# A change to a kernel

A Trainium2 kernel in raw Bass. Each change is traced through the code before it is run; then its result is given, and at the end why.

## The inputs

From the reference program:

~~~python
D_MODEL = 1024
BATCH = 1
SEQ = 256
DEPTH = 2
GRID_W = 64
N_MIXERS = 4
GROUP_WIDTH = D_MODEL // N_MIXERS
HEAD_DIM = 64
Q_BLOCK = 128
EPS = 1e-6
NA_HEADS = GROUP_WIDTH // HEAD_DIM
NA_WIN_ROWS = 8
NA_WIN_COLS = 16
DIFF_HEADS = GROUP_WIDTH // HEAD_DIM
DIFF_QK_DIM = HEAD_DIM // 2
DIFF_V_DIM = HEAD_DIM
GQA_HEADS = GROUP_WIDTH // HEAD_DIM
GQA_KV_HEADS = GQA_HEADS // 2
ROPE_THETA = 10000.0
MLA_HEADS = GROUP_WIDTH // HEAD_DIM
MLA_Q_LORA = GROUP_WIDTH
MLA_KV_LORA = GROUP_WIDTH // 2
MLA_NOPE_DIM = HEAD_DIM
MLA_ROPE_DIM = HEAD_DIM // 2
MLA_V_DIM = HEAD_DIM
D_FF = -(-8 * D_MODEL // (3 * 256)) * 256
IN_SIZES = (
    NA_HEADS * HEAD_DIM, NA_HEADS * HEAD_DIM, NA_HEADS * HEAD_DIM,
    DIFF_HEADS * 2 * DIFF_QK_DIM, DIFF_HEADS * 2 * DIFF_QK_DIM, DIFF_HEADS * DIFF_V_DIM,
    GQA_HEADS * HEAD_DIM, GQA_KV_HEADS * HEAD_DIM, GQA_KV_HEADS * HEAD_DIM,
    MLA_Q_LORA, MLA_KV_LORA, MLA_ROPE_DIM,
)
IN_WIDTH = sum(IN_SIZES)
A_HEADS = 8
TOP_K = 2
def setup_inputs(seed=0):
    out = dict(first_inputs(seed))
    for name, value in second_inputs(seed + 1).items():
        if name != "x":
            out[name + "_2"] = value
    return out
def setup_inputs(seed=0):
    import zlib
    import numpy as np
    out = dict(_drawn_inputs(seed))
    spreads = {}
    factors = {'gqa_q_norm': 4.39,
     'gqa_k_norm': 4.736,
     'mla_q_norm': 3.702,
     'ev_ckv_gain_2': 8.0,
     'ev_sinks_2': 64.0,
     'od_pe_k_2': 22.618,
     'od_pe_v_2': 4.062}
    for name, (base, spread) in spreads.items():
        noise = np.random.default_rng([zlib.crc32(name.encode()), seed]).standard_normal(out[name].shape)
        drawn = base * np.exp(spread * noise) if base else spread * noise
        out[name] = jnp.asarray(drawn.astype(out[name].dtype))
    for name, factor in factors.items():
        out[name] = (out[name] * factor).astype(out[name].dtype)
    return out
~~~

## The kernel

This version passes the check below. Parts that the changes do not touch are left out, as marked.

~~~python
import math
from contextlib import ExitStack, contextmanager
import numpy as np
import concourse.bass as bass
from concourse import mybir
F32 = mybir.dt.float32
U32 = mybir.dt.uint32
I32 = mybir.dt.int32
ALU = mybir.AluOpType
ACT = mybir.ActivationFunctionType
AX = mybir.AxisListType.X
P = 128
D = 1024
S = 256
T = S // P
# ... lines 16 to 21 left out
EPS, LN_EPS = 1e-6, 1e-5
# ... lines 23 to 29 left out
D_EXP = 3584
EXPERTS = 8
# ... lines 32 to 38 left out
WIDE = 1792
QUARTER = WIDE // 4
ROWS_OF = WIDE // P
WIDE_SLOT = 2 * WIDE
WIDE_SLOTS = 9
BODY = 1
TILE = 32
TILES = (3, 2, 3, 2, 3, 2, 3, 2)
RANKED = (3, 0, 4, 1, 5, 2, 6)
CAPS = tuple(TILE * n for n in TILES)
MANY, FEW = max(CAPS), min(CAPS)
# ... lines 50 to 53 left out
NEAR = 2 * ROWS - 1
# ... lines 55 to 73 left out
    after = np.where(apart >= 0, f(0), f(NEG))
# ... lines 75 to 94 left out
        self.count, self.last = {}, None
        self.turn = None
        self.ring = {r: 0 for r in RINGS}
    def tick(self, sem, *keys, by=1):
        self.count[sem.name] = self.count.get(sem.name, 0) + by
        self.last = (sem, self.count[sem.name])
        self.mark(*keys)
        return sem, by
# ... lines 103 to 110 left out
    def of(self, key, before=False):
        known = self.book["known"].get(key)
        if known is None:
            assert self.book["first"] or key[0] == "done", key
            return self.landed, 16
        name, value, loop = known[0].name, known[1], known[2]
        sem = self.book["sems"][name]
        step = self.book["step"].get((loop, name), 0)
        if self.turn and self.turn[0] == loop:
            value = value - (step if before else 0)
            assert value > 0, key
            return sem, self.turn[1] * step + value
        return sem, value + step * (LOOP_TURNS - 1)
    def own(self):
        sem, value = self.last or (self.landed, 16)
        if self.turn:
            return sem, self.turn[1] * self.book["step"].get((self.turn[0], sem.name), 0) + value
        return sem, value
# ... lines 129 to 143 left out
        for sem, value in self.count.items():
# ... lines 145 to 148 left out
        self.last = (self.last[0], self.count[self.last[0].name])
# ... lines 150 to 152 left out
def plan(a):
    stages, blocks, biases, vectors = [], [], [], []
    def block(src, p, k, c):
        blocks.append((src, p, k, c))
        return len(blocks) - 1
# ... lines 158 to 160 left out
        for c0 in range(first, width, 512):
# ... lines 162 to 172 left out
    def across(c, at, scale=1.0):
# ... lines 174 to 196 left out
        for c0 in range(0, width, 512):
# ... lines 198 to 212 left out
    before = norm("pre", vec=a["pre_mix_norm"][0])
# ... lines 214 to 281 left out
        before = norm("rms2", vec=a["post_mix_norm"][l], vec2=a["pre_ffn_norm"][l])
# ... lines 283 to 322 left out
    for asked, c0, c1, scale in ((latents, 0, 512, 1.0), (windowed, EV_Q, EV_Q + 512, HD ** -0.5)):
# ... lines 324 to 351 left out
    before, _ = cross(0, layer_norm(0, 0, early=True))
    stage("ffn", groups=dense(a["ff_w_gate_2"][0], a["ff_w_up_2"][0], a["ff_w_down_2"][0], D_FF), loose=True,
          turn=("X", before))
    before = layer_norm(0, 2)
# ... lines 356 to 390 left out
    before, attended = cross(1, layer_norm(1, 0, early=True))
# ... lines 392 to 394 left out
    steps = [{"m": m, "s": s} for m in range(EXPERTS) for s in range(D_EXP // WIDE)]
    downs = {}
    def columns_in(q, key, name):
        m, s = steps[q]["m"], steps[q]["s"]
        steps[q][key] = [block((name, m, slice(k, k + 2), slice(WIDE * s, WIDE * s + WIDE)), P, 2, WIDE)
# ... lines 400 to 412 stand in the diff
    groups = [ffn(a["moe_w_gate_2"][0, u // 2], a["moe_w_up_2"][0, u // 2], a["moe_w_down_2"][0, u // 2], D_EXP)
# ... lines 414 to 417 left out
    for kind, args in stages:
        if kind == "attend":
# ... lines 420 to 427 left out
            for m in range(len(args["preps"])):
                first = min(n for n, u in enumerate(units) if m in u["needs"])
                args["prep_at"].setdefault(args["preps"][m].get("at", max(first - 2, -1)), []).append(m)
    return stages, blocks, biases, vectors
def build(nc, a, out, book, cut=None):
    stages, blocks, biases, vectors = plan(a)
    if cut is not None:
        stages = stages[:cut] + [("store_x", {})]
# ... lines 436 to 439 left out
    memory_read = max([s["blocks"][0][0] for _, s in stages if s.get("lhs") == "memT"], default=None)
# ... lines 441 to 447 stand in the diff
        used_blocks |= {s[k] for k in ("uk", "uv") if k in s} | {b for k in ("w1", "w2") for b in s.get(k, ())}
    blocks = blocks[:max(used_blocks | {-1}) + 1]
# ... lines 450 to 452 left out
    with ExitStack() as ctx:
        def sb(name, shape, dt=F32):
            return ctx.enter_context(nc.sbuf_tensor(name, shape, dt))
# ... lines 456 to 458 left out
        def sem(name):
            book["sems"][name] = ctx.enter_context(nc.semaphore(name))
            return book["sems"][name]
        a_full, a_free, d_full, d_free, s_full, s_free, x_full, x_free = (
            sem(n) for n in ("a_full", "a_free", "d_full", "d_free", "s_full", "s_free", "x_full", "x_free"))
        filled = {"a": a_full, "d": d_full, "s": s_full, "x": x_full}
# ... lines 465 to 474 left out
        table_loaded, table_stored, line_stored, stored = (
            sem(n) for n in ("table_loaded", "table_stored", "line_stored", "stored"))
# ... lines 477 to 483 stand in the diff
        X = sb("X", [P, T, D])
        N = sb("N", [P, T, D])
# ... lines 486 to 491 left out
        O = sb("O", [P, T, D])
        PR = [sb("PR", [P, 2, T, S]), late[:, 6656:7680].rearrange("p (j t s) -> p j t s", j=2, t=T)]
# ... lines 494 to 496 left out
        ident = sb("ident", [P, P])
# ... lines 498 to 503 left out
        stat = sb("stat", [P, 64])
# ... lines 505 to 519 left out
        give = flat[:, 3200:3712].rearrange("p (b s) -> p b s", b=2)
        y_e = flat[:, 3712:4736]
        xg = hT[:, :, :].rearrange("p k s -> p (k s)").rearrange("p (b k s) -> p b k s", b=2, k=KD)
        slot_row = flat[:, 4736:4864]
        xs = [buf[:, 0:KD * SIDE].rearrange("p (k s) -> p k s", k=KD) for buf in (
            hT[:, :, :].rearrange("p k s -> p (k s)"), N[:, :, :].rearrange("p t c -> p (t c)"))]
        pick2 = flat[:, 2048:2048 + T * SIDE].rearrange("p (t s) -> p t s", t=T)
# ... lines 527 to 533 stand in the diff
        chosen = small[:, 32:48].rearrange("p (t e) -> p t e", t=T)
        load_f = small[:, 48:56]
# ... lines 536 to 541 left out
        earlier, every = QK[:, 0, 0, :], QK[:, 0, 1, :]
# ... lines 543 to 546 left out
        single, both, lower_sum, upper_sum = (PTf[:, 512 * i:512 * i + 512] for i in range(4))
# ... lines 548 to 581 left out
        KT = QK.rearrange("p a k n -> p (a k n)")[:, 0:512].rearrange("p (v g n) -> p v g n", v=2, g=2)
# ... lines 583 to 595 left out
        for n, (kind, args) in enumerate(stages):
# ... lines 597 to 606 left out
        for m, home in enumerate(bias_home):
# ... lines 608 to 629 left out
        def slot_view(n):
            _, p, k, c = blocks[n]
            i = slot_at(n)
            wide = first_slot <= n < past_slots
            home = room_of[:, WIDE_SLOT * i:WIDE_SLOT * (i + 1)] if wide else slots[:, i]
            return home[0:p, 0:k * c].rearrange("p (k c) -> p k c", k=k)
# ... lines 636 to 646 left out
        QI = NF[:, 0:1024]
        QT = QK.rearrange("p a k n -> p (a k n)")
# ... lines 649 to 655 stand in the diff
        def scattered_at(q):
            return [m for m in range(EXPERTS - 1) if turns_of_expert * (m + 1) + 1 == q]
        def gathered_at(q):
            return [g for g in range(1, EXPERTS // 2 + 1) if turns_of_expert * (2 * g - 1) - 1 == q]
        def ended_at(q):
            return q > 0 and q % turns_of_expert == 0
        def side(m):
            return (m + 1) // 2
        def sides(g):
            return [m for m in (2 * g - 1, 2 * g) if 0 <= m < EXPERTS]
        def columns_of(m):
            return slice(FEW, SIDE) if TILES[m] == 3 else slice(0, FEW)
# ... lines 668 to 680 left out
        block = ctx.enter_context(nc.Block())
        def bank(lane, r):
            n = lane.ring[r]
            lane.ring[r] += 1
            return ps[r, n % RINGS[r]], n
        def emptied(lane, r, n):
            return lane.back(("free", r), n - RINGS[r])
# ... lines 688 to 692 left out
        def _(sp):
# ... lines 694 to 710 left out
            for n in range(1, expert_stages[0]["first"] if expert_stages else len(blocks)):
                src = blocks[n][0]
                if isinstance(src, tuple):
                    name, m, ks, cs = src
                    if m and m not in expert_of:
                        sp.wait_ge(*lane.of(("ranked",)))
                        expert_of[m] = sp.value_load(loads[0:1, m - 1:m], min_val=1, max_val=EXPERTS - 1)
# ... lines 718 to 724 stand in the diff
                    sp.wait_ge(*lane.of(("lines",)))
                    for v, h0 in ((0, 0), (1, 8)):
                        sp.dma_start(line_d[v, h0:16, :, 0:384], lines[h0:16, v, 0:384].unsqueeze(1).broadcast_to(
                            [16 - h0, P, 384])).then_inc(*lane.tick(line_stored, ("line_stored",), by=16))
                if first_slot + WIDE_SLOTS <= n:
                    sp.wait_ge(*lane.of(("used", n - WIDE_SLOTS)))
# ... lines 731 to 755 left out
            for s in expert_stages:
                for n in range(s["first"] - WIDE_SLOTS, s["first"]):
                    sp.wait_ge(*lane.of(("used", n)))
                sp.wait_ge(*lane.of(("loads", 0)))
                start = dict(lane.count)
                n = sp.value_load(over, min_val=0, max_val=S)
                with sp.If(n > 0):
# ... lines 763 to 779 stand in the diff
            with nc.allow_non_contiguous_dma(reason="small tables"):
                pool.dma_start(ident[:, :], a["c_ident"]).then_inc(*lane.tick(ident_landed, ("ident",), by=16))
# ... lines 782 to 902 left out
        def _(pe):
            lane = Lane(book, "tensor", x_landed[0])
            state = {"group": 0, "pair": 0, "pass": 0, "e_group": 0}
            def slot(n):
                pe.wait_ge(*lane.of(("weights", n)))
                return slot_view(n)
# ... lines 909 to 1061 left out
                def values(u):
                    unit = units[u]
                    g, dv = unit["group"], unit["dv"]
                    if unit["first"]:
                        value_bank[stage_n, g] = bank(lane, "x")
                        pe.wait_ge(*emptied(lane, "x", value_bank[stage_n, g][1]))
                    b, n = value_bank[stage_n, g]
                    for j, job in enumerate(unit["jobs"]):
                        pe.wait_ge(*lane.of(("pt", stage_n, u, j)))
                        name, c = job["v"]
                        for t in range(T):
                            o = (t * groups[g]["slots"] + job["slot"]) * dv
                            kcs = [kc for kc, tt in turns(unit) if tt == t]
                            for kc in kcs:
                                last = pe.matmul(b[:, o:o + dv], PT[:, u % 2, j, turned_at[kc, t], :],
                                                 named[name][:, kc, c:c + dv], start=(kc == kcs[0]),
                                                 stop=(kc == kcs[-1]))
                    last.then_inc(*lane.tick(x_full, ("values", stage_n, u), *([("full", "x", n)] if unit["last"] else [])))
# ... lines 1080 to 1360 left out
            def gather(g):
                pe.wait_ge(*lane.of(("picked", g)))
                cut, parts = gather_cuts(g)
# ... lines 1364 to 1372 left out
            def turn_weights(g):
                pe.wait_ge(*lane.of(("weighed", g)))
# ... lines 1375 to 1383 stand in the diff
                pe.wait_ge(*lane.of(("y_e", m)))
                misc_bank["scatter", m] = [bank(lane, "s") for _ in range(2 * T)]
# ... lines 1386 to 1397 stand in the diff
                banks = wide_bank[w, q] = [(r, *bank(lane, r)) for r in rings[0:tiles]]
                for j, block_n in enumerate(steps_of[q][w]):
                    v = slot(block_n)
                    for k in (2 * j, 2 * j + 1):
                        for c, (r, b, n) in enumerate(banks):
                            if k == 0:
                                pe.wait_ge(*emptied(lane, r, n))
                            for i in range(4):
                                last = pe.matmul(b[TILE * i:TILE * i + TILE, 0:QUARTER], x[:, k, TILE * c:TILE * c + TILE],
                                                 v[:, k % 2, QUARTER * i:QUARTER * i + QUARTER], start=(k == 0),
                                                 stop=(k == KD - 1))
                            read = [("used", block_n)] if k % 2 and c == tiles - 1 else []
                            if k == KD - 1:
                                last.then_inc(*lane.tick(filled[r], ("full", r, n), *read))
                            elif read:
                                last.then_inc(*lane.tick(down_done, *read))
            def wide_down(q, downs):
# ... lines 1415 to 1421 left out
                products = []
                if TILES[m] == 3:
                    for row in range(0, ROWS_OF, 2):
                        for o in range(2):
                            products += [(0, j, c, row + o, half) for j, (c, half) in enumerate(((0, 0), (1, 0), (2, 0), (2, 1)))]
                        products += [(1, j, c, row + o, 1) for j, (c, o) in enumerate(((0, 0), (1, 0), (0, 1), (1, 1)))]
# ... lines 1428 to 1446 stand in the diff
                    elif read:
                        last.then_inc(*lane.tick(down_done, *read))
            def first_slots(steps, downs):
                for q in range(len(steps)):
# ... lines 1451 to 1453 left out
                    for done in scattered_at(q):
                        scatter(done)
                    for g in gathered_at(q):
# ... lines 1457 to 1467 stand in the diff
                state["pass"] += 1
# ... lines 1469 to 1528 left out
            for n, (kind, s) in enumerate(stages):
# ... lines 1530 to 1574 left out
                    first_slots(s["steps"], s["downs"])
                elif kind == "experts":
# ... lines 1577 to 1582 stand in the diff
                    with pe.Else():
                        pe.wait_ge(*before)
# ... lines 1585 to 1590 left out
        def _(act):
            lane = Lane(book, "scalar", x_landed[0])
            state = {"pair": 0, "root": 0, "pass": 0, "e_group": 0}
            def root():
                r = state["root"]
                state["root"] += 1
                act.wait_ge(*lane.of(("variance", r)))
                w = book["width"].get(r, 1)
                act.activation(stat[:, 0:w], stat[:, 0:w], ACT.Sqrt).then_inc(*lane.tick(act_order, ("root", r)))
# ... lines 1600 to 1743 left out
            def gathered(g):
                cut, parts = gather_cuts(g)
                w = cut.stop - cut.start
                for ks, (b, n) in zip(parts, misc_bank["gather", g]):
                    act.wait_ge(*lane.of(("full", "a", n)))
                    act.activation(xs[g % 2][:, ks[0]:ks[-1] + 1, cut], b[:, 0:len(ks) * w].rearrange(
                        "p (k s) -> p k s", k=len(ks)), ACT.Copy).then_inc(
                        *lane.tick(a_free, ("free", "a", n), *[("xg", m) for m in sides(g)]))
            def weights_turned(g):
                b, n = misc_bank["turn", g]
                act.wait_ge(*lane.of(("full", "a", n)))
# ... lines 1755 to 1768 stand in the diff
                    return
                b, n = bank(lane, "x")
                act.wait_ge(*lane.of(("full", "x", n)))
                if m >= 2:
                    act.wait_ge(*lane.of(("summed", m - 2)))
                act.activation(upper, b[64:P, :], ACT.Copy).then_inc(*lane.tick(act_order, ("upper", m)))
            def first_slots(steps, downs):
                for q in range(len(steps)):
# ... lines 1777 to 1783 left out
                        gathered(g)
                    for g in [0] if q == 0 else gathered_at(q):
# ... lines 1786 to 1793 stand in the diff
                state["pass"] += 1
                for k0 in (0, 4):
                    b, n = bank(lane, "a")
                    act.wait_ge(*lane.of(("full", "a", n)))
                    act.activation(xg[:, m % 2, k0:k0 + 4, :].rearrange("p k s -> p (k s)"), b[:, :], ACT.Copy).then_inc(
# ... lines 1799 to 1816 left out
            for n, (kind, s) in enumerate(stages):
# ... lines 1818 to 1835 left out
                elif kind == "norm":
# ... lines 1837 to 1844 stand in the diff
                elif kind == "ffn":
                    ffn(s, n)
                elif kind == "index_scores":
# ... lines 1848 to 1851 left out
                    act.activation(QT[0:HD, 0:S], b[0:HD, 0:S], ACT.Copy).then_inc(*lane.tick(act_order))
# ... lines 1853 to 1925 left out
                elif kind == "experts":
                    start, before = dict(lane.count), lane.own()
                    with act.If(state["tokens"] > 0):
# ... lines 1929 to 1934 stand in the diff
                            act.sem_inc(sem, count)
                leave(lane, n)
        @block.vector
        def _(dve):
            lane = Lane(book, "vector", x_landed[0])
            state = {"pair": 0, "root": 0, "group": 0, "pass": 0, "e_group": 0}
            def do(ins, *keys, sem=dve_order):
                ins.then_inc(*lane.tick(sem, *keys))
                dve.wait_ge(*lane.own())
            def post(ins, *keys, sem=dve_order):
                ins.then_inc(*lane.tick(sem, *keys))
            def start_root(width, source, scale, eps):
                r = state["root"]
                state["root"] += 1
                book["width"][r] = width
                do(dve.tensor_scalar(stat[:, 0:width], source, scale, eps, ALU.mult, ALU.add), ("variance", r))
                return r
            def end_root(width, r):
                dve.wait_ge(*lane.of(("root", r)))
                do(dve.reciprocal(stat[:, 0:width], stat[:, 0:width]))
# ... lines 1955 to 1960 left out
            def use_vec(m):
                dve.wait_ge(*lane.of(("vec", m)))
                return vec[:, m % VEC_SLOTS, :]
# ... lines 1964 to 1980 left out
                                do(dve.tensor_tensor(part, part, b[:, :], ALU.add), ("free", r, n), sem=emptying[r])
# ... lines 1982 to 1989 left out
                                 *([] if joint else [("free", r, n)]), ("vec_used", s["vec"]), sem=emptying[r])
# ... lines 1991 to 1997 left out
                           ("vec_used", m), tile)
# ... lines 1999 to 2003 left out
                                                        ALU.add), ("free", r, n), sem=emptying[r])
# ... lines 2005 to 2007 left out
                        do(dve.scalar_tensor_tensor(x, x, mu, g, ALU.subtract, ALU.mult), ("vec_used", s["gain"]))
                        end_root(1, r)
                        do(dve.scalar_tensor_tensor(x, x, stat[:, 0:1], shift, ALU.mult, ALU.add),
                           ("vec_used", s["shift"]), tile)
            def last_norm(s):
                g, shift = use_vec(s["gain"]), use_vec(s["shift"])
                dve.wait_ge(*lane.own())
                r = start_root(T, stat[:, 33:36:2], 1.0, LN_EPS)
                for t in range(T):
                    for c in (0, 512):
                        o, x = O[:, t, c:c + 512], X[:, t, c:c + 512]
                        post(dve.scalar_tensor_tensor(x, o, stat[:, 32 + 2 * t:33 + 2 * t], g[:, c:c + 512],
                                                      ALU.subtract, ALU.mult), ("vec_used", s["gain"]))
                    if t == 0:
                        end_root(T, r)
                    dve.wait_ge(*lane.own())
                    for c in (0, 512):
# ... lines 2025 to 2030 stand in the diff
                do(dve.bn_aggr(stat[:, 32 + 2 * t:34 + 2 * t], stat[:, 36:48]))
# ... lines 2032 to 2093 left out
            def attend(s, stage_n, head=False):
# ... lines 2095 to 2097 left out
                def maxima(u):
                    unit = units[u]
                    for j, job in enumerate(unit["jobs"]):
# ... lines 2101 to 2108 left out
                        if job.get("selected"):
                            for t in range(T):
                                keys = seen(unit, t)
                                ins = dve.tensor_tensor(tile[:, t, 0:keys], tile[:, t, 0:keys], score[:, t, 0:keys],
# ... lines 2113 to 2131 left out
                def normed(g):
# ... lines 2133 to 2155 left out
                           ("free", "x", n), sem=x_free)
# ... lines 2157 to 2162 left out
                    for at, (s0, k, name, c) in enumerate(group["out"]):
                        o = named[name][:, :, c:c + k * dv].rearrange("p t (s c) -> p t s c", c=dv)
                        ins = dve.tensor_tensor(o, got[:, :, s0:s0 + k, :],
# ... lines 2166 to 2212 left out
                do(dve.tensor_tensor(cmp_sc, b[:, 0:480], cmp_bias, ALU.add), ("free", "d", n), sem=d_free)
# ... lines 2214 to 2235 left out
                        post(dve.tensor_copy(O[:, t, 512 * c:512 * c + 512], b[:, :]), ("free", r, n), sem=x_free)
# ... lines 2237 to 2271 left out
                do(dve.tensor_copy(x, b[:, 0:2 * w]), ("free", "d", n), sem=d_free)
# ... lines 2273 to 2291 left out
                                           ALU.add), ("free", "d", n), sem=d_free)
# ... lines 2293 to 2299 left out
                                         pairs.unsqueeze(2).broadcast_to(heads), ALU.mult), ("free", "d", n), sem=d_free)
# ... lines 2301 to 2320 left out
                       *([("free", "d", n)] if t else []), sem=d_free)
# ... lines 2322 to 2330 left out
                do(dve.tensor_copy(load_f, b[:, 0:8]), ("free", "d", n), sem=d_free)
# ... lines 2332 to 2377 left out
            def place_of(t, m):
                return placed_at[:, t, m - 1:m] if m else place[:, t, 0:1]
            def gate_of(t, m):
                return gate_at[:, t, m - 1:m] if m else gate_t[:, t, 0:1]
# ... lines 2382 to 2387 left out
            def weights(g):
                if g:
# ... lines 2390 to 2404 stand in the diff
                    post(dve.tensor_copy(y_e[0:FEW, 512:1024], b[FEW:P, :]), ("free", "x", n), ("y_e", m), sem=x_free)
                    return
                post(dve.tensor_copy(y_e[0:MANY, 0:512], b[0:MANY, :]), sem=x_free)
                post(dve.tensor_copy(y_e[64:MANY, 512:1024], b[MANY:P, :]), ("free", "x", n), sem=x_free)
                b, n = bank(lane, "x")
                dve.wait_ge(*lane.of(("upper", m)))
                dve.wait_ge(*lane.of(("full", "x", n)))
                post(dve.tensor_tensor(y_e[0:64, 512:1024], upper, b[0:64, :], ALU.add), ("free", "x", n), ("y_e", m),
                     ("summed", m), sem=x_free)
            def gather_out(m):
                for t in range(T):
                    for half in range(2):
                        b, n = misc_bank["scatter", m][2 * t + half]
# ... lines 2418 to 2427 stand in the diff
                        picks(g)
# ... lines 2429 to 2436 stand in the diff
                        post(dve.tensor_tensor(gated[:, c, :], gated[:, c, :], b[:, 0:QUARTER], ALU.mult), ("free", r, n),
# ... lines 2438 to 2440 left out
                    dve.wait_ge(*lane.own())
                    tiles = TILES[steps[q]["m"]]
                    for i, turned in enumerate(turned_of(q)):
                        for c in range(tiles):
# ... lines 2445 to 2452 stand in the diff
                state["pass"] += 1
                dve.wait_ge(*lane.back(("gathered",), m - 2))
                dve.wait_ge(*lane.back(("weigh_turned",), m - 2))
                for t in range(T):
                    at = place[:, t, bass.ds(e, 1)]
# ... lines 2458 to 2509 left out
                                     first[:, P:3 * P].rearrange("p (m s) -> p m s", m=2), ALU.add), ("free", r, n), sem=joined)
# ... lines 2511 to 2515 left out
                do(dve.tensor_tensor(c[:, 1, 0], u[:, 1], m[:, 3], ALU.add), ("free", r, n), ("joined", w, p), sem=joined)
# ... lines 2517 to 2528 left out
                do(dve.tensor_tensor(t4, b21, t2, ALU.subtract), ("down_summed", group["down"]), sem=down_summed)
# ... lines 2530 to 2534 left out
                do(dve.tensor_tensor(both, single, m6[:, :], ALU.add), ("free", r6, n6), sem=alone)
                do(dve.tensor_tensor(lower_sum, both, m7[:, :], ALU.add), ("free", r7, n7), sem=alone)
                post(dve.tensor_tensor(upper_sum, both, m5[:, :], ALU.add), sem=alone)
                do(dve.tensor_tensor(corner, lower_sum, m5[:, :], ALU.add), ("free", r5, n5), sem=alone)
# ... lines 2539 to 2562 left out
                        dve.tensor_tensor(target, silu[p % 2], whole["up"], ALU.mult).then_inc(
                            *lane.tick(dve_order, ("hidden", p)))
# ... lines 2565 to 2575 left out
            for n, (kind, s) in enumerate(stages):
# ... lines 2577 to 2581 left out
                if kind == "lines":
                    b, m = bank(lane, "d")
                    dve.wait_ge(*lane.of(("full", "d", m)))
                    for v in range(2):
                        do(dve.tensor_tensor(lines[:, v, :], b[0:16, :], line_mask[:, v, :], ALU.add),
# ... lines 2587 to 2594 stand in the diff
                    head_norms(s)
                elif kind == "mla_keys":
# ... lines 2597 to 2640 left out
                elif kind == "ffn":
                    ffn(s["groups"], n)
# ... lines 2643 to 2654 stand in the diff
                            dve.sem_inc(sem, count)
                leave(lane, n)
# ... lines 2657 to 2668 left out
    for _ in range(2):
# ... lines 2670 to 2677 left out
~~~

## The check

Each version is built for the chip and then run in the instruction-level simulator with its race detector on. The run must end, and the outputs must be finite and agree with the reference within bounds. A version can fail by a data race, a semaphore race, a deadlock, NaN or inf, wrong values, a read of memory that it has not written, or a refusal by the build. The simulator fills memory that was never written with NaN and refuses most reads of bytes that still belong to an earlier tile.

## Change 1, to the kernel above

~~~diff
--- before.py
+++ after.py
@@ -400,13 +400,15 @@
                          for k in range(0, KD, 2)]
     def lower(q):
         m, s = steps[q]["m"], steps[q]["s"]
-        downs[q] = [block(("moe_w_down_2", m, s, j), P, 1, WIDE_SLOT) for j in range(4)]
+        cuts = [0, 7, 14, 21, 28] if q < len(steps) - 1 else [0, 7, 14, 21, 26, 28]
+        downs[q] = [(c0, c1, block(("moe_w_down_2", m, s, slice(512 * c0, 512 * c1)), P, 1, 512 * (c1 - c0)))
+                    for c0, c1 in zip(cuts, cuts[1:])]
     first_slot = len(blocks)
     for q in range(len(steps)):
         columns_in(q, "gate", "moe_w_gate_2")
+        columns_in(q, "up", "moe_w_up_2")
         if q:
             lower(q - 1)
-        columns_in(q, "up", "moe_w_up_2")
     lower(len(steps) - 1)
     stage("first_slots", steps=steps, downs=downs, first=first_slot, loose=True)
     first = len(blocks)
@@ -441,7 +443,7 @@
     used_blocks = {b[0] for _, s in stages for b in s.get("blocks", []) if b[0] is not None}
     for _, s in stages:
         used_blocks |= {b for q in s.get("steps", []) for key in ("gate", "up") for b in q[key]}
-        used_blocks |= {b for down in s.get("downs", {}).values() for b in down}
+        used_blocks |= {b for down in s.get("downs", {}).values() for _, _, b in down}
         for g in s.get("groups", []):
             for x in (g if isinstance(g, list) else [g]):
                 used_blocks |= {x["gate"], x["up"], x["down"]}
@@ -477,7 +479,7 @@
         dve_order, act_order, pool_order, exped, maxed = (
             sem(n) for n in ("dve_order", "act_order", "pool_order", "exped", "maxed"))
         tokens_summed, weights_summed, joined = (sem(n) for n in ("tokens_summed", "weights_summed", "joined"))
-        down_summed, alone = sem("down_summed"), sem("alone")
+        down_summed, alone, normalised = sem("down_summed"), sem("alone"), sem("normalised")
         room_of = sb("slots", [P, (SLOTS + LATE) * SLOT])
         slots = room_of[:, 0:SLOTS * SLOT].rearrange("p (i c) -> p i c", i=SLOTS)
         late = room_of[:, SLOTS * SLOT:(SLOTS + LATE) * SLOT]
@@ -527,7 +529,7 @@
         weigh2 = flat[:, 2560:2560 + T * SIDE].rearrange("p (t s) -> p t s", t=T)
         upper = flat[0:64, 3200:3712]
         gated = flat[:, 0:3 * QUARTER].rearrange("p (c n) -> p c n", c=3)
-        gives = PR[0][0:MANY, :, :, :].rearrange("p a t s -> p (a t s)").rearrange("p (b e s) -> p b e s", b=2, e=2)
+        gives = PR[0][:, :, :, :].rearrange("p a t s -> p (a t s)").rearrange("p (b e s) -> p b e s", b=2, e=2)
         turned_room = [PT[:, :, :, :, :].rearrange("p a j k n -> p (a j k n)")[:, 672 * i:672 * i + 672] for i in range(3)]
         turned_room.append(flat[:, 3 * QUARTER:3 * QUARTER + 672])
         place = small[:, 16:32].rearrange("p (t e) -> p t e", t=T)
@@ -649,7 +651,8 @@
         turns_of_expert = D_EXP // WIDE
         steps_of = [s for kind, s in stages if kind == "first_slots"][0]["steps"]
         sums_bank = {}
-        wide_bank, misc_bank = {}, {}
+        wide_bank, misc_bank, final_bank = {}, {}, {}
+        last_stage = [s for kind, s in stages if kind == "last_norm"][0]
         def turned_of(q):
             tiles = TILES[q // turns_of_expert]
             return [turned_room[2 * (q % 2) + i][:, 0:7 * TILE * tiles].rearrange("p (b s) -> p b s", b=7) for i in range(2)]
@@ -718,7 +721,7 @@
                     w = a[name][0, bass.ds(expert_of[m], 1)] if m else a[name][0, 0:1]
                     if name == "moe_w_down_2":
                         src = w.rearrange("e (s p k) c -> p (e s) (k c)", p=P, k=ROWS_OF)[
-                            :, ks:ks + 1, WIDE_SLOT * cs:WIDE_SLOT * cs + WIDE_SLOT]
+                            :, ks:ks + 1, cs]
                     else:
                         src = w.rearrange("e (k p) c -> p (e k) c", p=P)[:, ks, cs]
                 if n == second_ffn:
@@ -763,17 +766,20 @@
                     with lane.loop(sp, 2) as e:
                         for groups in s["groups"]:
                             expert(e, groups)
+                    for t in range(T):
+                        for c in (0, 512):
+                            sp.wait_ge(*lane.of(("last", t, c)))
+                            sp.dma_start(out[0, t * P:(t + 1) * P, c:c + 512], X[:, t, c:c + 512]).then_inc(stored, 16)
                 with sp.Else():
                     added = {sem.name: count for sem, count in lane.since(start)}
                     for i in range(SLOTS):
                         sp.wait_ge(*lane.of(("weights", first_slot - SLOTS + (i - first_slot) % SLOTS)))
                         sp.sem_inc(slot_landed[i], added[slot_landed[i].name])
-            for t in range(T):
-                for c in (0, 512):
-                    sp.wait_ge(*lane.of(("last", t, c)))
-                    sp.dma_start(out[0, t * P:(t + 1) * P, c:c + 512], X[:, t, c:c + 512]).then_inc(
-                        *lane.tick(stored, ("stored",), by=16))
-            sp.wait_ge(*lane.own())
+                    for t in range(T):
+                        for c in (0, 512):
+                            sp.wait_ge(*lane.of(("normalised", t, c)))
+                            sp.dma_start(out[0, t * P:(t + 1) * P, c:c + 512], N[:, t, c:c + 512]).then_inc(stored, 16)
+            sp.wait_ge(stored, 2 * T * 16)
         @block.gpsimd
         def _(pool):
             lane = Lane(book, "gpsimd", x_landed[0])
@@ -1375,9 +1381,9 @@
                 b, n = misc_bank["turn", g] = bank(lane, "a")
                 pe.wait_ge(*emptied(lane, "a", n))
                 for i, m in enumerate(sides(g)):
+                    rows, cut = (P, slice(0, P)) if m == EXPERTS - 1 else (CAPS[m], columns_of(m))
                     for t in range(T):
-                        last = pe.transpose(b[0:CAPS[m], (i * T + t) * P:(i * T + t + 1) * P],
-                                            weigh2[:, t, columns_of(m)], ident[:, :])
+                        last = pe.transpose(b[0:rows, (i * T + t) * P:(i * T + t + 1) * P], weigh2[:, t, cut], ident[:, :])
                 last.then_inc(*lane.tick(a_full, ("full", "a", n), *[("weigh_turned", m) for m in sides(g)]))
             def scatter(m):
                 pe.wait_ge(*lane.of(("give", m)))
@@ -1386,12 +1392,27 @@
                 for t in range(T):
                     for half in range(2):
                         b, n = misc_bank["scatter", m][2 * t + half]
-                        if m == EXPERTS - 1 and half:
-                            pe.wait_ge(*lane.of(("y_half", m)))
                         pe.wait_ge(*emptied(lane, "s", n))
                         pe.matmul(b[:, :], gives[0:CAPS[m], side(m) % 2, m % 2, t * P:(t + 1) * P],
                                   y_e[0:CAPS[m], 512 * half:512 * half + 512], start=True, stop=True).then_inc(
                             *lane.tick(s_full, ("full", "s", n), ("given", m)))
+            def begin_sums():
+                pe.wait_ge(*lane.of(("added", EXPERTS - 2)))
+                for t, r in enumerate("sd"):
+                    final_bank[t] = [(r, *bank(lane, r)) for _ in range(2)]
+                    for half, (r, b, n) in enumerate(final_bank[t]):
+                        pe.wait_ge(*emptied(lane, r, n))
+                        pe.matmul(b[:, :], ident[:, :], O[:, t, 512 * half:512 * half + 512], start=True, stop=False)
+            def scatter_last():
+                m = EXPERTS - 1
+                pe.wait_ge(*lane.of(("give", m)))
+                pe.wait_ge(*lane.of(("y_e", m)))
+                pe.wait_ge(*lane.of(("y_half", m)))
+                for t in range(T):
+                    for half, (r, b, n) in enumerate(final_bank[t]):
+                        rows = slice(FEW * half, FEW * half + FEW)
+                        pe.matmul(b[:, :], gives[rows, side(m) % 2, m % 2, t * P:(t + 1) * P], y_e[rows, 0:512],
+                                  start=False, stop=True).then_inc(*lane.tick(filled[r], ("full", r, n), ("given", m)))
             def wide_columns(q, w, rings):
                 m, tiles = steps_of[q]["m"], TILES[steps_of[q]["m"]]
                 x = xs[side(m) % 2][:, :, columns_of(m)]
@@ -1428,19 +1449,20 @@
                 else:
                     for row in range(ROWS_OF):
                         products += [(0, j, c, row, half) for j, (c, half) in enumerate(((0, 0), (1, 0), (0, 1), (1, 1)))]
-                home = [(2 * row + half) // 7 for _, _, _, row, half in products]
+                home = [[c0 <= 2 * row + half < c1 for c0, c1, _ in downs[q]].index(True) for _, _, _, row, half in products]
                 finals = {max(i for i, p in enumerate(products) if p[0] == a): a for a in range(TILES[m] - 1)}
                 for i, (a, j, c, row, half) in enumerate(products):
                     b, n = sums_bank[m][a]
+                    c0, _, block_n = downs[q][home[i]]
                     if home[i] not in home[:i]:
-                        slot(downs[q][home[i]])
-                    at = 512 * ((2 * row + half) % 7)
+                        slot(block_n)
+                    at = 512 * (2 * row + half - c0)
                     before = [p for p in products[:i] if p[0:2] == (a, j)]
                     behind = [p for p in products[i + 1:] if p[0:2] == (a, j)]
                     last = pe.matmul(b[TILE * j:TILE * j + TILE, :], turned[row // 7][:, row % 7, TILE * c:TILE * c + TILE],
-                                     slot_view(downs[q][home[i]])[:, 0, at:at + 512], start=(s == 0 and not before),
+                                     slot_view(block_n)[:, 0, at:at + 512], start=(s == 0 and not before),
                                      stop=(s == turns_of_expert - 1 and not behind))
-                    read = [] if home[i] in home[i + 1:] else [("used", downs[q][home[i]])]
+                    read = [] if home[i] in home[i + 1:] else [("used", block_n)]
                     read += [("wide_down", q)] if i == len(products) - 1 else []
                     if s == turns_of_expert - 1 and i in finals:
                         last.then_inc(*lane.tick(x_full, ("full", "x", n), *read))
@@ -1457,11 +1479,12 @@
                         gather(g)
                     for g in [0] if q == 0 else gathered_at(q):
                         turn_weights(g)
+                    wide_columns(q, "up", "aas")
                     if q:
                         wide_down(q - 1, downs)
-                    wide_columns(q, "up", "aas")
+                begin_sums()
                 wide_down(len(steps) - 1, downs)
-                scatter(EXPERTS - 1)
+                scatter_last()
                 state["pass"], state["e_group"] = EXPERTS, 0
             def expert(groups):
                 m = state["pass"]
@@ -1577,6 +1600,7 @@
                     start, before = dict(lane.count), lane.own()
                     tokens = pe.value_load(over, min_val=0, max_val=S)
                     with pe.If(tokens > 0):
+                        pe.wait_ge(*lane.of(("outcome", T - 1, 1)))
                         with lane.loop(pe, 2) as e:
                             for groups in s["groups"]:
                                 expert(groups)
@@ -1755,14 +1779,15 @@
                 for i, m in enumerate(sides(g)):
                     if m >= 4:
                         act.wait_ge(*lane.of(("given", m - 4)))
-                    act.activation(gives[0:CAPS[m], g % 2, m % 2, :], b[0:CAPS[m], i * S:i * S + S], ACT.Copy).then_inc(
+                    rows = P if m == EXPERTS - 1 else CAPS[m]
+                    act.activation(gives[0:rows, g % 2, m % 2, :], b[0:rows, i * S:i * S + S], ACT.Copy).then_inc(
                         *lane.tick(a_free, ("free", "a", n), ("give", m)))
             def outcome(m):
                 b, n = bank(lane, "x")
                 if m == EXPERTS - 1:
                     act.wait_ge(*lane.of(("given", m - 1)))
                     act.wait_ge(*lane.of(("full", "x", n)))
-                    act.activation(y_e[0:FEW, 512:1024], b[FEW:P, :], ACT.Copy).then_inc(
+                    act.activation(y_e[:, S:2 * S], b[:, S:2 * S], ACT.Copy).then_inc(
                         *lane.tick(act_order, ("y_half", m)))
                     return
                 if TILES[m] < 3:
@@ -1786,8 +1811,15 @@
                         weights_turned(g)
                     if ended_at(q):
                         outcome(q // turns_of_expert - 1)
+                act.activation(stat[:, 63:64], ident[:, 0:1], ACT.Sqrt).then_inc(*lane.tick(act_order))
                 outcome(EXPERTS - 1)
-                act.activation(stat[:, 63:64], ident[:, 0:1], ACT.Sqrt).then_inc(*lane.tick(act_order))
+                for t in range(T):
+                    root()
+                for t in range(T):
+                    for half, (r, b, n) in enumerate(final_bank[t]):
+                        act.wait_ge(*lane.of(("lowered", t, half)))
+                        act.activation(O[:, t, 512 * half:512 * half + 512], b[:, :], ACT.Copy).then_inc(
+                            *lane.tick(a_free, ("free", r, n), ("outcome", t, half)))
                 state["pass"], state["e_group"] = EXPERTS, 0
             def expert(groups):
                 m = state["pass"]
@@ -1837,8 +1869,6 @@
                     for _ in range(T if s["early"] else 1):
                         norm_roots(s)
                 elif kind == "latent_norm":
-                    root()
-                elif kind == "last_norm":
                     root()
                 elif kind == "head_norms":
                     root()
@@ -1929,6 +1959,7 @@
                         with lane.loop(act, 2) as e:
                             for groups in s["groups"]:
                                 expert(groups)
+                        root()
                     with act.Else():
                         act.wait_ge(*before)
                         for sem, count in lane.since(start):
@@ -2025,6 +2056,22 @@
                         x = X[:, t, c:c + 512]
                         post(dve.scalar_tensor_tensor(x, x, stat[:, t:t + 1], shift[:, c:c + 512], ALU.mult, ALU.add),
                              ("vec_used", s["shift"]), ("last", t, c))
+            def last_tile(s, t):
+                g, shift = use_vec(s["gain"]), use_vec(s["shift"])
+                halves = [(half, slice(512 * half, 512 * half + 512), *final_bank[t][half]) for half in range(2)]
+                for half, c, r, b, n in halves:
+                    dve.wait_ge(*lane.of(("full", r, n)))
+                    do(dve.bn_stats(stat[:, 36 + 6 * half:42 + 6 * half], b[:, :]))
+                do(dve.bn_aggr(stat[:, 32:34], stat[:, 36:48]))
+                root_n = start_root(1, stat[:, 33:34], 1.0, LN_EPS)
+                for half, c, r, b, n in halves:
+                    post(dve.scalar_tensor_tensor(N[:, t, c], b[:, :], stat[:, 32:33], g[:, c], ALU.subtract, ALU.mult),
+                         ("lowered", t, half), ("vec_used", s["gain"]))
+                end_root(1, root_n)
+                for half, c, r, b, n in halves:
+                    post(dve.scalar_tensor_tensor(N[:, t, c], N[:, t, c], stat[:, 0:1], shift[:, c], ALU.mult, ALU.add),
+                         ("vec_used", s["shift"]), ("normalised", t, c.start), sem=normalised)
+                dve.wait_ge(*lane.own())
             def moments(t):
                 for c in range(2):
                     do(dve.bn_stats(stat[:, 36 + 6 * c:42 + 6 * c], O[:, t, 512 * c:512 * c + 512]))
@@ -2390,15 +2437,16 @@
                     dve.wait_ge(*lane.of(("weigh_turned", sides(g - 1)[-1])))
                 for m in sides(g):
                     for t in range(T):
-                        post(dve.tensor_scalar(weigh2[:, t, columns_of(m)], slot_row[:, 0:CAPS[m]], place_of(t, m),
-                                               gate_of(t, m), ALU.is_equal, ALU.mult), ("weighed", g))
+                        for first in (0, FEW) if m == EXPERTS - 1 else (columns_of(m).start,):
+                            post(dve.tensor_scalar(weigh2[:, t, first:first + CAPS[m]], slot_row[:, 0:CAPS[m]],
+                                                   place_of(t, m), gate_of(t, m), ALU.is_equal, ALU.mult), ("weighed", g))
             def outcome(m):
                 if m:
                     dve.wait_ge(*lane.of(("given", m - 1)))
                 b, n = bank(lane, "x")
                 dve.wait_ge(*lane.of(("full", "x", n)))
                 if m == EXPERTS - 1:
-                    post(dve.tensor_copy(y_e[0:FEW, 0:512], b[0:FEW, :]), ("free", "x", n), ("y_e", m), sem=x_free)
+                    post(dve.tensor_copy(y_e[:, 0:S], b[:, 0:S]), ("free", "x", n), ("y_e", m), sem=x_free)
                     return
                 if TILES[m] < 3:
                     post(dve.tensor_copy(y_e[0:FEW, 0:512], b[0:FEW, :]), sem=x_free)
@@ -2418,10 +2466,7 @@
                         dve.wait_ge(*lane.of(("full", "s", n)))
                         y = O[:, t, 512 * half:512 * half + 512]
                         dve.tensor_tensor(y, y, b[:, :], ALU.add).then_inc(
-                            *lane.tick(s_free, ("free", "s", n)))
-                    if m == EXPERTS - 1:
-                        dve.wait_ge(*lane.own())
-                        moments(t)
+                            *lane.tick(s_free, ("free", "s", n), ("added", m)))
             def first_slots(steps, downs):
                 for q in range(len(steps)):
                     for g in gathered_at(q):
@@ -2429,8 +2474,6 @@
                         weights(g)
                     for m in scattered_at(q):
                         gather_out(m)
-                    if ended_at(q):
-                        outcome(q // turns_of_expert - 1)
                     dve.wait_ge(*lane.of(("gate_silu", q)))
                     for c, (r, b, n) in enumerate(wide_bank["up", q]):
                         dve.wait_ge(*lane.of(("full", r, n)))
@@ -2445,8 +2488,11 @@
                             post(dve.transpose(turned[:, :, TILE * c:TILE * c + TILE],
                                                gated[:, c, :].rearrange("p (i b) -> p b i", b=ROWS_OF)[:, 7 * i:7 * i + 7, :]),
                                  ("wide_turned", q), sem=wide_freed)
+                    if ended_at(q):
+                        outcome(q // turns_of_expert - 1)
                 outcome(EXPERTS - 1)
-                gather_out(EXPERTS - 1)
+                for t in range(T):
+                    last_tile(last_stage, t)
                 state["pass"], state["e_group"] = EXPERTS, 0
             def expert(groups, start, e):
                 m = state["pass"]
@@ -2587,8 +2633,6 @@
                            ("lines",), ("free", "d", m), sem=d_free)
                 elif kind == "norm":
                     norm(s, n)
-                elif kind == "last_norm":
-                    last_norm(s)
                 elif kind == "first_slots":
                     first_slots(s["steps"], s["downs"])
                 elif kind == "head_norms":
@@ -2643,12 +2687,14 @@
                 elif kind == "experts":
                     start, before = dict(lane.count), lane.own()
                     with dve.If(state["tokens"] > 0):
+                        dve.wait_ge(*lane.of(("outcome", T - 1, 1)))
                         with lane.loop(dve, 2) as e:
                             for first, groups in zip(s["starts"], s["groups"]):
                                 expert(groups, first, e)
                         dve.wait_ge(*lane.own())
                         for t in range(T):
                             moments(t)
+                        last_norm(last_stage)
                     with dve.Else():
                         dve.wait_ge(*before)
                         for sem, count in lane.since(start):
~~~

### Trace

1. Hunks in order.
- 400: down blocks become (c0, c1, block), five for the last step; block order is gate, up, down(q-1).
- 441, 721: unpacking and source slice follow.
- 479: semaphore `normalised`.
- 529: `gives` spans 128 partitions.
- 651: `final_bank`, `last_stage`.
- 766: stores move into If (from X) and Else (from N); final wait on `stored`.
- 1381: 128-row transpose for expert 7.
- 1392: `begin_sums`, `scatter_last` on rings "s" and "d".
- 1449: `home` from the cuts.
- 1479: PE order is up, down, then `begin_sums`, last down, `scatter_last`.
- 1600, 2687: waits on ("outcome", 1, 1).
- 1779: 128-row `gives`; ScalarE copies `b[:, S:2*S]` of the x bank.
- 1811: Sqrt warm-up, two `root()`, bank-to-O copies.
- 1869, 1959, 2633: `last_norm` and its root move into the If.
- 2056: `last_tile`.
- 2437: `weigh2` written twice for expert 7; VectorE copies `b[:, 0:S]`.
- 2466 to 2488: key ("added", m); `outcome` moves to the end of the step.

2. Block shapes. A partition row of the down source holds 14 × 1024 = 14336 = 28 × 512 elements, so the last cut 512 × 28 ends on the row. Widths are 3584 for seven units, and 2560 and 1024 for cuts 21–26 and 26–28, all within `WIDE_SLOT` = 3584. Row 13, half 1 gives unit 27, home 4, `at` = 512, reading 512:1024 of a 1024-wide view: inside. Row 3, half 1 gives unit 7, home 1, `at` = 0. DMA order gate, up, down(q-1) matches PE's new order, so the wait `("used", n - WIDE_SLOTS)` points at blocks that PE consumes earlier.

3. Does the new order deadlock in the step loop? `turns_of_expert` = 3584/1792 = 2, 16 steps. At q = 2: PE runs gate(2), up(2), down(1). At q = 2: VectorE multiplies up(2), transposes, then `outcome(0)` waits for ("full","x") from down(1), which needs wide_turned(1) and its own weights. At q = 3 PE's `scatter(0)` waits on ("y_e", 0), ticked at VectorE's end of q = 2. At q = 15 `scatter(6)` waits on y_e 6 from the end of q = 14, and `gather_out(6)` ticks ("added", 6), which `begin_sums` waits for. ScalarE's `outcome` at q = 2 waits on down(1), which follows up(2). Up(2) waits on ring "a" and "s" frees. The place of silu(2) in ScalarE's step is in lines left out.

4. `begin_sums`. ("added", 6) is re-marked on each tick, so its value is that of the last add into O, on `s_free`; the earlier adds on O are ticked on the same semaphore in VectorE order. Banks: t = 0 takes two "s" banks, waiting for `emptied`, freed by `gather_out(6)` or the up product of q = 15, both on VectorE before `outcome(7)`. Operands are fp32 SBUF, output 512 columns, one bank, `start=True`. The down matmuls in between target x banks, so the written bits of the final banks stay set for `start=False`. `RINGS` is left out.

5. `scatter_last` operands. half 0: `gives[0:64]` and `y_e[0:64, 0:512]`; half 1: rows 64:128 of both, so the start partitions match. The two row tiles write different banks. `weigh2[:, t, 0:128]` is written as columns 0:64 and 64:128 with the same one-hot weights, and `sides(4)` = [7], so nothing else shares it. `gives[0:128, 0, 1]` is written by ScalarE under ("give", 7). y_e columns 0:256 come from VectorE and 256:512 from ScalarE, and PE waits for both keys. The arithmetic reproduces the old halves.

6. The x bank of expert 7. PE ticks `x_full` with ("full","x",n) on the final down matmul. ScalarE: `act.wait_ge(("given", 6))`, `act.wait_ge(("full","x",n))`, then reads `b[:, S:2 * S]`. VectorE: the same two waits, then reads `b[:, 0:S]`. Both `bank(lane, "x")` calls name the one accumulator of expert 7, as in the passing code.

7. What separated these reads before? The old lines read `b[0:FEW, :]` on VectorE (partitions 0–63, quadrants 0 and 1) and `b[FEW:P, :]` on ScalarE (quadrants 2 and 3). The new lines split by columns: both cover partitions 0–127 of one 2 KiB bank. The Trainium skill, "PSUM — Partial Sum Buffer", states that two engines on one bank × quadrant collide, read against read included and at disjoint columns too, while different quadrants of a bank run clean.

8. Is there an order between them? ScalarE's previous instruction is the warm-up Sqrt, which waits on nothing from VectorE; ScalarE has no wait on ("y_e", 7). VectorE's previous instructions are the transposes of q = 15, and it has no wait on ("y_half", 7). The ticks go to `act_order` and `x_free`, and PE waits on them, afterwards. Both engines are released by the same `x_full` value, so the two reads are unordered on every schedule: a PSUM bank conflict.

9. The final banks. VectorE reads bank (t, half) in `bn_stats` and again in the instruction that ticks ("lowered", t, half); ScalarE's copy waits for that key and VectorE does not read that bank again. While ScalarE reads (1, 0), VectorE may read (1, 1), a different bank. ScalarE's write to O follows PE's read of O through full → lowered. These are ordered.

10. Roots. VectorE `start_root` for t = 0 ticks ("variance", r); ScalarE `root()` answers; `end_root` waits. The write of `stat[:, 0:1]` for t = 1 follows `dve.wait_ge(*lane.own())` on the last `normalised` tick. The `stat[:, 32:34]` rewrite follows `end_root`'s `do`. Root counts match: two in `first_slots`, one in the If on both engines. ScalarE does both roots before any copy, so no cycle forms. The Sqrt reads `stat[:, 0:1]` while VectorE reads columns 32:33, which are disjoint.

11. Semaphores. ("free", r, n) for "s" and "d" banks is ticked on `a_free` by ScalarE, which also ticks the "a" frees, so one engine increments it in order; `of` takes the semaphore from the key. `normalised` reaches +1..+4 on VectorE, one value per store. `stored` gets four increments of 16 in either branch, and the wait for 64 needs all four. In the If branch ("last", t, c) is marked after the loop; the `loop` bookkeeping that fixes its value is left out.

12. N as output buffer. `xs[1]` aliases N; its last reader is wide_columns for expert 6 (side 3), long before the ("full") waits in `last_tile`. Expert 7 uses `xs[0]`. That alias is clear.

13. Weighing. Shapes, operand rules and wait chains in the printed lines hold, so no build refusal or deadlock is seen ahead of the end of `first_slots`. The first fault found is step 8: ScalarE and VectorE read the same x bank in the same quadrants with no semaphore between them, on every schedule. The forecast is a PSUM bank conflict reported as a data race at `outcome(EXPERTS - 1)`.

Verdict before the run: it fails with a data race (chance of passing: 17 in 100).

### Result

The version failed with a data race.

~~~text
PsumBankConflict: PSUM bank conflict (core 0): Activation READ(ps_x1) and the earlier DVE READ(ps_x1) both use PSUM bank 7, partitions 0-31, and nothing orders them: the earlier instruction is DVE instruction #1750 and engine Activation is only synchronized with DVE instructions through #1749.
Prior Instruction I-17903 : DVE TensorCopy wait:S[x_full]>=82 out=[dt.float32@proj_set+3712:[[4928, 128], [1, 256]]] in=[dt.float32@ps_x1_set:[[512, 128], [1, 256]]]  update:S[x_free]++1
Current Instruction I-14275 : ACT Activation wait:S[x_full]>=82 out=[dt.float32@proj_set+3968:[[4928, 128], [1, 256]]] in=[dt.float32@ps_x1_set+256:[[512, 128], [1, 256]], 0, 1, 0] func=ActivationFunctionType.Copy  update:S[act_order]++1
~~~

## Trying a fix

Steps 7 and 8 found it. The message's DVE TensorCopy is VectorE's `b[:, 0:S]` and its Activation is ScalarE's `b[:, S:2 * S]`, both at `x_full` >= 82 on `ps_x1`, bank 7. Splitting by partitions again, with both copies into columns 0:512, separates their quadrants.

~~~diff
--- before.py
+++ after.py
@@ -1788,5 +1788,5 @@
                     act.wait_ge(*lane.of(("given", m - 1)))
                     act.wait_ge(*lane.of(("full", "x", n)))
-                    act.activation(y_e[:, S:2 * S], b[:, S:2 * S], ACT.Copy).then_inc(
+                    act.activation(y_e[FEW:P, 0:512], b[FEW:P, :], ACT.Copy).then_inc(
                         *lane.tick(act_order, ("y_half", m)))
                     return
@@ -2447,5 +2447,5 @@
                 dve.wait_ge(*lane.of(("full", "x", n)))
                 if m == EXPERTS - 1:
-                    post(dve.tensor_copy(y_e[:, 0:S], b[:, 0:S]), ("free", "x", n), ("y_e", m), sem=x_free)
+                    post(dve.tensor_copy(y_e[0:FEW, 0:512], b[0:FEW, :]), ("free", "x", n), ("y_e", m), sem=x_free)
                     return
                 if TILES[m] < 3:
~~~

VectorE reads partitions 0 to 63 and ScalarE 64 to 127, as in the passing kernel, so no quadrant is shared. The two writes fill exactly the rows that `scatter_last` reads, and it waits for both keys. No semaphore count changes. The remaining risk is a fault hidden behind this one: the final banks, the reordered roots or the stores from `N`. The printed waits there appear complete, but the ring bookkeeping is left out. Chance of passing: 84 in 100.

The patched version passed the check.

The pass confirms that the partition split removes the conflict and that no hidden fault shows in the check; the patched version was not run on a chip. The patch cures the fault and keeps the two reads unordered. It gives up the change's split by columns: each copy again covers 512 columns instead of 256. A ScalarE wait on `("y_e", m)` before its read would keep the column split, but give up the overlap.

## Why change 1 failed

The rule comes from the Trainium skill, "PSUM — Partial Sum Buffer": two engines on one bank × 32-partition quadrant collide, reads against reads included. Before the change the two reads were equally unordered, but `b[0:FEW, :]` and `b[FEW:P, :]` kept them in different quadrants. By the same page, overlapping reads on a chip raise `PSUM_COLLISION` and mostly return wrong data, so results would be at risk wherever the reads overlap (not run).

The trace in hindsight. Steps 7 and 8 decided it, and they hold. Steps 3, 4 and 11 rested in part on left-out lines (ScalarE's silu position, `RINGS`, the `loop` bookkeeping). Steps 3 and 4 each also hold a false detail about ring "s". At q = 2 and q = 15 the experts are 1 and 7, each with two tiles, so `rings[0:tiles]` takes only "aa" of "aas". Up(2) waits on no "s" free, and the up product of q = 15 frees no "s" bank. Neither detail bears on the fault. The patched version ran to the end with the reordered step loop, so that order does not deadlock. It keeps `begin_sums`, `last_tile` and the bank-to-O copies unchanged, which settles the rest of step 4 and steps 9 and 10 for the simulator; which branch of the If ran is not shown.

To carry over. When a change splits the evacuation of one PSUM bank between ScalarE and VectorE, list the partitions each one reads: a split by columns shares quadrants and needs a semaphore between the two reads, while a split at a multiple of 32 partitions does not.
